# A change to a kernel

A Trainium2 kernel in Tile. Each change is traced through the code before it is run; then its result is given, and at the end why.

## The inputs

From the reference program:

~~~python
D_MODEL = 1024
BATCH = 1
SEQ = 2048
DEPTH = 1
CHUNK = 64
D_MIX = D_MODEL
M_WIDTH = D_MIX // 2
M_HEADS = 4
M_HEAD_DIM = M_WIDTH // M_HEADS
M_CONV = 4
F_WIDTH = D_MIX // 4
F_HEADS = 4
F_HEAD_DIM = F_WIDTH // F_HEADS
Q_BLOCK = 128
C_WIDTH = D_MIX - M_WIDTH - F_WIDTH
C_GROUPS = 4
C_KERNEL = 31
RMS_EPS = 1e-6
LN_EPS = 1e-5
IN_WIDTHS = (M_WIDTH, M_WIDTH, M_WIDTH, M_WIDTH, M_WIDTH, M_HEADS, M_HEADS,
             F_WIDTH, F_WIDTH, F_WIDTH, F_WIDTH, F_HEADS,
             C_WIDTH, C_WIDTH, C_WIDTH)
D_IN = 5 * M_WIDTH + 2 * M_HEADS + 4 * F_WIDTH + F_HEADS + 3 * C_WIDTH
kernel_name = "hybrid_mlstm_fox_conformer_adaln"
_first_inputs = setup_inputs
_narrow_inputs = setup_inputs
~~~

The reference program's inputs, by name, type and shape:

~~~text
x: float32 [1, 2048, 1024]
c: float32 [1, 1024]
norm_g: float32 [1, 1024]
w_ada: float32 [1, 1024, 3072]
b_ada: float32 [1, 3072]
w_in: float32 [1, 1024, 4364]
b_in: float32 [1, 4364]
m_conv_w: float32 [1, 4, 1024]
m_conv_b: float32 [1, 1024]
m_hn_g: float32 [1, 512]
c_dw_w: float32 [1, 31, 256]
c_dw_b: float32 [1, 256]
c_ln_g: float32 [1, 256]
c_ln_b: float32 [1, 256]
w_out: float32 [1, 1024, 1024]
final_g: float32 [1024]
~~~

## The kernel

This version passes the check below. Parts that the changes do not touch are left out, as marked.

~~~python
from contextlib import ExitStack
import concourse.bass as bass
import concourse.tile as tile
from concourse import mybir
from concourse.masks import make_identity
from concourse._compat import with_exitstack
F32 = mybir.dt.float32
F32R = mybir.dt.float32r
AF = mybir.ActivationFunctionType
ALU = mybir.AluOpType
AX = mybir.AxisListType
PSUM = bass.MemoryType.PSUM
DRAM = bass.MemoryType.DRAM
P = 128
S = 2048
D = 1024
KT = D // P
DIN = 4364
TB = 512
NB = S // TB
NTT = TB // P
H = 4
# ... lines 23 to 25 left out
MQ, MK, MV, MO, MZ, MI = 0, 512, 1024, 1536, 2048, 2560
FQ, FK, FV, FZ, FF = 2568, 2824, 3080, 3336, 3592
CA, CG, CZ = 3596, 3852, 4108
R_C, R_NG, R_BADA, R_BQK, R_BMZ, R_BFQ, R_BFZ, R_BCA = 0, 8, 16, 40, 48, 52, 56, 58
R_HN, R_MCB, R_MCW, R_DWB, R_LNG, R_LNB, R_END = 64, 68, 76, 108, 110, 112, 114
# ... lines 31 to 51 left out
):
    nc = tc.nc
    v, s, g, pe, dma = nc.vector, nc.scalar, nc.gpsimd, nc.tensor, nc.sync
    def dram(ap, offset, pattern):
        return bass.AP(tensor=ap.tensor, offset=offset, ap=pattern)
    def rows(ap, offset, n):
        return dram(ap, offset, [[P, n], [1, P]])
    def bcast(ap, offset, n):
        return dram(ap, offset, [[0, P], [1, n]])
    const = ctx.enter_context(tc.tile_pool(name="const", bufs=1))
# ... lines 62 to 68 left out
    nb_d = scratch.tile([H, S], F32, name="nb_d")
    rr_d = scratch.tile([NB, H, TB], F32, name="rr_d")
    ir_d = scratch.tile([NB, H, TB], F32, name="ir_d")
    ident = const.tile([P, P], F32, name="ident")
    make_identity(nc, ident)
    one = const.tile([P, 1], F32, name="one")
    g.memset(one, 1.0)
    nhalf = const.tile([P, 8], F32, name="nhalf")
    g.memset(nhalf, -0.5)
    cols = const.tile([P, R_END], F32, name="cols")
    colsh = const.tile([P, R_END], F32, name="colsh")
    colse = const.tile([P, 2], F32, name="colse")
    dww = const.tile([P, 62], F32, name="dww")
    gs = const.tile([P, KT], F32, name="gs")
    shift = const.tile([P, KT], F32, name="shift")
    csil = const.tile([P, KT], F32, name="csil")
    halo_m = const.tile([P, 8, 3], F32, name="halo_m")
    halo_c = const.tile([P, 2, 30], F32, name="halo_c")
    mcar = const.tile([H, 1], F32, name="mcar")
    ncar = const.tile([H, 1], F32, name="ncar")
# ... lines 89 to 95 stand in the diff
    hpool = left1.enter_context(tc.tile_pool(name="hpool", bufs=1))
    xpool = left1.enter_context(tc.tile_pool(name="xpool", bufs=2))
    ps1 = ExitStack()
    psp = ps1.enter_context(tc.tile_pool(name="psp", bufs=3, space=PSUM))
# ... lines 100 to 109 stand in the diff
            xt = xpool.tile([P, D], F32, name=f"x{b}_{tt}", tag="x", bufs=4)
            dma.dma_start(xt, x[0, b * TB + tt * P : b * TB + (tt + 1) * P, :])
            s2 = xpool.tile([P, 2], F32, name=f"s2{b}_{tt}", tag="s2", bufs=4)
            for n in range(2):
                sq = xpool.tile([P, TB], F32, name=f"sq{b}_{tt}{n}", tag="hf", bufs=2)
                s.activation(sq, xt[:, n * TB : (n + 1) * TB], AF.Square, accum_out=s2[:, n : n + 1])
            ss = xpool.tile([P, 1], F32, name=f"ss{b}_{tt}", tag="ss", bufs=4)
            v.tensor_tensor(ss, s2[:, 0:1], s2[:, 1:2], op=ALU.add)
            v.tensor_scalar(ss, ss, 1.0 / D, RMS_EPS, op0=ALU.mult, op1=ALU.add)
            g.tensor_tensor(ss, ss, nhalf[:, 0:1], op=ALU.pow)
            v.tensor_scalar(xt, xt, ss, None, op0=ALU.mult)
            xts.append(xt)
        hi, lo = [], []
        for k in range(KT):
            if pre is not None:
                pre(k)
            pt = psx.tile([P, 512], F32, name=f"xT{b}_{k}", tag="x")
            for tt in range(NTT):
# ... lines 128 to 135 stand in the diff
            lo.append(hl)
        return hi, lo
    def split_unit(name, pieces):
        width = sum(n for _, n in pieces)
        whs, wls = [], []
        for hf in range(2):
            wr = wraw.tile([P, 4, 268], F32, name=f"wr_{name}_{hf}", tag="wr")
            o = 0
            for col, n in pieces:
                dma.dma_start(
                    wr[:, :, o : o + n],
                    dram(w_in, hf * 4 * P * DIN + col, [[DIN, P], [P * DIN, 4], [1, n]]),
                )
                o += n
# ... lines 150 to 156 stand in the diff
            wls.append(wl)
        return whs, wls
# ... lines 159 to 173 stand in the diff
        useq.append((f"f1{b}", [(FK, 256)]))
    upos = [0]
    uready = []
    backlog = []
    stages = []
    def prefetch():
# ... lines 180 to 191 stand in the diff
    early = [1] * 3 + [0] * 3
    def proj_psum(name):
        if early:
            if early.pop():
                return psm.tile([P, 512], F32, name=name, tag="m")
        return psp.tile([P, 512], F32, name=name, tag="p")
    def mm_cm(name, w, h, m):
        ps = proj_psum(f"pc_{name}")
        cs = slice(m * P, (m + 1) * P)
        n = 0
        for k in range(KT):
            wh, wl = w[0][k // 4][:, k % 4, cs], w[1][k // 4][:, k % 4, cs]
            for a, r in ((wh, h[0][k]), (wh, h[1][k]), (wl, h[0][k])):
                pe.matmul(ps, a, r, start=(n == 0), stop=(n == 3 * KT - 1))
                n += 1
        return ps
    def mm_tm(name, w, h, tt, width):
        ps = proj_psum(f"pt_{name}")
        cs = slice(tt * P, (tt + 1) * P)
        n = 0
        for k in range(KT):
            wh, wl = w[0][k // 4][:, k % 4, 0:width], w[1][k // 4][:, k % 4, 0:width]
            for a, r in ((h[0][k], wh), (h[0][k], wl), (h[1][k], wh)):
                pe.matmul(ps[:, 0:width], a[:, cs], r, start=(n == 0), stop=(n == 3 * KT - 1))
                n += 1
        return ps
    def unit_v(b, h):
# ... lines 219 to 227 stand in the diff
                ps[:, 256:268].rearrange("p (a e) -> p a e", e=4),
                btok[:, 256:268].rearrange("p (a e) -> p a e", e=4),
                op=ALU.add,
            )
            vv = vf.rearrange("p (a b e) -> p a b e", b=2, e=64)
            vo = vs.rearrange("p (a b e) -> p a b e", b=2, e=128)
            hi = [vo[:, :, 0, 0:64], vo[:, :, 1, 64:128]]
            lo = [vo[:, :, 0, 64:128], vo[:, :, 1, 0:64]]
            for i in range(2):
                s.copy(hi[i], vv[:, :, i, :])
                v.tensor_tensor(lo[i], vv[:, :, i, :], hi[i].bitcast(F32), op=ALU.subtract)
            g.dma_start(v_d[b * NTT + tt], vs)
        return G
    def gates(b, G):
        xg = G.rearrange("p t (a e) -> p t a e", e=32)[:, :, 1:3, 0:4]
        ab = mpool.tile([P, NTT, 2, 4], F32, name=f"ab{b}", tag="ab", bufs=1)
        v.tensor_scalar(ab, xg, -1.0, None, op0=ALU.mult)
        v.tensor_tensor(ab, ab, xg, op=ALU.max)
        s.activation(ab, ab, AF.Exp, scale=-1.0)
        s.activation(ab, ab, AF.Ln, bias=one)
        v.tensor_scalar(xg, xg, 0.0, None, op0=ALU.min)
        v.tensor_tensor(xg, xg, ab, op=ALU.subtract)
        pg = psx.tile([P, 512], F32, name=f"pg{b}", tag="x")
        for tt in range(NTT):
            pe.transpose(pg[0:96, tt * P : (tt + 1) * P], G[:, tt, :], ident)
# ... lines 253 to 259 stand in the diff
        v.tensor_tensor_scan(nbr, o4.to_broadcast([H, TB]), pg[64:68, :], ncar, ALU.mult, ALU.subtract)
        v.tensor_copy(ncar, nbr[:, TB - 1 : TB])
        dma.dma_start(nb_d[:, b * TB : (b + 1) * TB], nbr)
        ones_c = o4.to_broadcast([H, P])
        for cc in range(NTT):
            sl = slice(cc * P, (cc + 1) * P)
            v.tensor_tensor_scan(br[:, sl], ones_c, pg[32:36, sl], 0.0, ALU.mult, ALU.add)
        ar = T2[0:4, :]
        v.tensor_tensor(ar, pg[0:4, :], br, op=ALU.subtract)
        v.tensor_copy(mp[:, 0:1], mcar)
        for cc in range(NTT):
            sl = slice(cc * P, (cc + 1) * P)
            last = cc * P + P - 1
            v.tensor_tensor_scan(rr[:, sl], ones_c, ar[:, sl], mp[:, cc : cc + 1], ALU.mult, ALU.max)
            v.tensor_tensor(mp[:, cc + 1 : cc + 2], br[:, last : last + 1], rr[:, last : last + 1], op=ALU.add)
        v.tensor_copy(mcar, mp[:, 4:5])
        v.tensor_scalar(nl, rr[:, P - 1 : TB : P], -1.0, None, op0=ALU.mult)
        v.tensor_tensor(br, br, rr, op=ALU.add)
        s.activation(T2[64:68, :], br, AF.Exp, scale=-1.0)
        for cc in range(NTT):
            sl = slice(cc * P, (cc + 1) * P)
            s.activation(ir[:, sl], rr[:, sl], AF.Exp, bias=mp[:, cc : cc + 1], scale=-1.0)
            s.activation(T2[32:36, sl], ar[:, sl], AF.Exp, bias=nl[:, cc : cc + 1], scale=1.0)
        dma.dma_start(rr_d[b], rr)
        dma.dma_start(ir_d[b], ir)
        pg2 = psx.tile([P, 512], F32, name=f"pg2{b}", tag="x")
        for tt in range(NTT):
            pe.transpose(pg2[:, tt * 96 : (tt + 1) * 96], T2[:, tt * P : (tt + 1) * P], ident[0:96, 0:96])
        gc = mpool.tile([P, NTT, 96], F32, name=f"gc{b}", tag="gc", bufs=2)
        v.tensor_copy(gc, pg2[:, 0 : NTT * 96].rearrange("p (t e) -> p t e", e=96))
        return gc
    def unit_fqk(b, h, which):
        w = load_unit(f"f{which}{b}")
        dst = (q_d, k_d)[which]
        for m in range(2):
            ps = mm_cm(f"f{which}{b}_{m}", w, h, m)
            qf = cpool.tile([P, 542], F32, name=f"qf{which}{b}{m}", tag="c")[:, 0:TB]
            if which == 0:
# ... lines 298 to 305 stand in the diff
            g.dma_start(dst[m, 1, :, b * TB : (b + 1) * TB], lo)
    def silu2(name, ps, bcol, pool, tag, bufs):
        f = cpool.tile([P, 542], F32, name=f"f_{name}", tag="c")[:, 0:TB]
        s.activation(f, ps, AF.Identity, bias=cols[:, bcol : bcol + 1])
        t = cpool.tile([P, 542], F32, name=f"t_{name}", tag="c")[:, 0:TB]
        s.activation(t, ps, AF.Tanh, bias=colsh[:, bcol : bcol + 1], scale=0.5)
        o = pool.tile([P, 542], F32, name=f"o_{name}", tag=tag, bufs=bufs)[:, 0:TB]
        v.scalar_tensor_tensor(o, t, 1.0, f, op0=ALU.add, op1=ALU.mult)
        return o
# ... lines 315 to 326 stand in the diff
        g.dma_start(yt_lo[row : row + P, b * TB : (b + 1) * TB], lo)
    def units_conv(b, h):
        wa = load_unit(f"ca{b}")
        av = []
        for m in range(2):
            ps = mm_cm(f"ca{b}_{m}", wa, h, m)
            f = cpool.tile([P, 542], F32, name=f"ca{b}_{m}", tag="c")
            s.activation(f[:, 0:TB], ps, AF.Identity, bias=cols[:, R_BCA + m : R_BCA + m + 1])
            av.append(f)
        wg = load_unit(f"cg{b}")
        accs = []
        for m in range(2):
            ps = mm_cm(f"cg{b}_{m}", wg, h, m)
            t = cpool.tile([P, 542], F32, name=f"tg{b}_{m}", tag="c")[:, 0:TB]
            s.activation(t, ps, AF.Tanh, bias=colsh[:, R_BCA + 2 + m : R_BCA + 3 + m], scale=0.5)
            u = cpool.tile([P, 542], F32, name=f"uc{b}_{m}", tag="c")
            g.tensor_copy(u[:, 0:30], halo_c[:, m, :])
            v.scalar_tensor_tensor(u[:, 30:542], t, 1.0, av[m][:, 0:TB], op0=ALU.add, op1=ALU.mult)
            g.tensor_copy(halo_c[:, m, :], u[:, TB : TB + 30])
            acc = cpool.tile([P, 542], F32, name=f"ac{b}_{m}", tag="c")[:, 0:TB]
            s.activation(acc, u[:, 0:TB], AF.Identity, bias=cols[:, R_DWB + m : R_DWB + m + 1],
                         scale=dww[:, m : m + 1])
            for j in range(1, 31):
                backlog.append(lambda acc=acc, u=u, i=2 * j + m, j=j: v.scalar_tensor_tensor(
                    acc, u[:, j : j + TB], dww[:, i : i + 1], acc, op0=ALU.mult, op1=ALU.add))
            accs.append(acc)
        return accs
    def conv_fin(b, h, accs):
        while backlog:
# ... lines 356 to 361 stand in the diff
            for tt in range(NTT):
                pe.transpose(pd[:, tt * P : (tt + 1) * P], accs[m][:, tt * P : (tt + 1) * P], ident)
            bs = cpool.tile([P, 8, 8], F32, name=f"bs{b}_{m}", tag="bs", bufs=2)
            for i in range(8):
                v.bn_stats(bs[:, i, 0:6], pd[:, i * 64 : (i + 1) * 64])
                v.bn_aggr(bs[:, i, 6:8], bs[:, i, 0:6])
            v.tensor_scalar(bs[:, :, 7], bs[:, :, 7], LN_EPS, None, op0=ALU.add)
            g.tensor_tensor(bs[:, :, 7], bs[:, :, 7], nhalf, op=ALU.pow)
            xt = cpool.tile([P, 542], F32, name=f"xtc{b}_{m}", tag="c")[:, 0:TB]
            xt3 = xt.rearrange("p (a e) -> p a e", e=64)
            v.tensor_tensor(xt3, pd.rearrange("p (a e) -> p a e", e=64),
                            bs[:, :, 6:7].to_broadcast([P, 8, 64]), op=ALU.subtract)
            v.tensor_tensor(xt3, xt3, bs[:, :, 7:8].to_broadcast([P, 8, 64]), op=ALU.mult)
            px = psx.tile([P, 512], F32, name=f"px{b}_{m}", tag="x")
            for tt in range(NTT):
                pe.transpose(px[:, tt * P : (tt + 1) * P], xt[:, tt * P : (tt + 1) * P], ident)
            xn = cpool.tile([P, 542], F32, name=f"xnc{b}_{m}", tag="c")[:, 0:TB]
            t = cpool.tile([P, 542], F32, name=f"tcv{b}_{m}", tag="c")[:, 0:TB]
            s.activation(t, px, AF.Tanh, bias=colsh[:, R_LNB + m : R_LNB + m + 1],
                         scale=colsh[:, R_LNG + m : R_LNG + m + 1])
# ... lines 382 to 390 left out
        for tt in range(NTT):
# ... lines 392 to 401 left out
        for tt in range(NTT):
# ... lines 403 to 408 left out
    def units_qk(b, h, hd):
        w = load_unit(f"qk{b}_{hd}")
        res = []
        for m in range(2):
# ... lines 413 to 418 left out
            acc = mpool.tile([P, TB], F32, name=f"am{b}_{hd}_{m}", tag="qk", bufs=4)
# ... lines 420 to 435 left out
    def mlstm(b, hd, q, k, v1, so, z, gc):
        nm = f"{b}_{hd}"
        j = hd % 2
        d = {}
        def big(tag, bufs):
            t = mpool.tile([P, TB], F32, name=f"{tag}{nm}", tag=tag, bufs=bufs)
            return t.rearrange("p (t e) -> p t e", e=P)
        def s0():
            E = big("E", 2)
            dma.dma_start(E, dram(rr_d, (b * H + hd) * TB, [[0, P], [P, NTT], [1, P]]))
            ib = big("ib", 2)
            dma.dma_start(ib, dram(ir_d, (b * H + hd) * TB, [[0, P], [P, NTT], [1, P]]))
            g.affine_select(out=E, in_=E, pattern=[[0, NTT], [1, P]], compare_op=ALU.is_ge,
                            fill=-NEG, base=0, channel_multiplier=-1)
            for cc in range(NTT):
                s.activation(E[:, cc, :], E[:, cc, :], AF.Exp, bias=gc[:, cc, hd : hd + 1], scale=-1.0)
            dec = mpool.tile([P, NTT], F32, name=f"dec{nm}", tag="dec", bufs=2)
            v.tensor_copy(dec, ib[:, :, P - 1])
            pk = psm.tile([P, 512], F32, name=f"pk{nm}", tag="m")
            for cc in range(NTT):
                pe.transpose(pk[:, cc * P : (cc + 1) * P], k[:, cc * P : (cc + 1) * P], ident)
            psT = psm.tile([P, 512], F32, name=f"psT{nm}", tag="m")
# ... lines 458 to 464 stand in the diff
            )
            v.scalar_tensor_tensor(E, psT.rearrange("p (t e) -> p t e", e=P), 0.25 * KS, E,
                                   op0=ALU.mult, op1=ALU.mult)
            v.scalar_tensor_tensor(ib, q.rearrange("p (t e) -> p t e", e=P), 0.5, ib,
                                   op0=ALU.mult, op1=ALU.mult)
            d.update(E=E, ib=ib, dec=dec, wk=wk)
        def s1():
            pu = [psm.tile([P, 512], F32, name=f"pu{nm}_{i}", tag="m") for i in range(2)]
            Cs = mpool.tile([P, 3, 129], F32, name=f"Cs{nm}", tag="Cs", bufs=2)
            for cc in range(NTT):
                pe.matmul(pu[cc // 3][:, (cc % 3) * 129 : (cc % 3 + 1) * 129], d["wk"][:, cc, :], v1[:, cc, j, :],
                          start=True, stop=True)
            cin = carry[hd]
            d["C"] = [cin] + [Cs[:, i, :] for i in range(3)]
            for cc in range(NTT - 1):
                v.scalar_tensor_tensor(Cs[:, cc, :], cin, d["dec"][:, cc : cc + 1],
                                       pu[0][:, cc * 129 : (cc + 1) * 129], op0=ALU.mult, op1=ALU.add)
                cin = Cs[:, cc, :]
            last = mpool.tile([P, 129], F32, name=f"car{nm}", tag=f"car{hd}", bufs=2)
            v.scalar_tensor_tensor(last, cin, d["dec"][:, 3:4], pu[1][:, 0:129], op0=ALU.mult, op1=ALU.add)
            carry[hd] = last
        def s2():
            hv = big("hv", 2)
# ... lines 488 to 506 left out
            for cc in range(NTT):
                v.tensor_scalar(hv[:, cc, :], hv[:, cc, :], st[:, cc, 6:7], st[:, cc, 0:1],
                                op0=ALU.subtract, op1=ALU.mult)
            d["hv"] = hv
        def s3():
            ph = psm.tile([P, 512], F32, name=f"ph{nm}", tag="m")
            for cc in range(NTT):
                pe.transpose(ph[:, cc * P : (cc + 1) * P], d["hv"][:, cc, :], ident)
            v.scalar_tensor_tensor(z, ph, colsh[:, R_HN + hd : R_HN + hd + 1], z, op0=ALU.mult, op1=ALU.mult)
            store_y(f"m{nm}", z, hd * P, b)
        return [s0, s1, s2, s3]
    def gate_row():
        gacc = xpool.tile([P, D], F32, name="gacc", tag="x", bufs=4)
        for k in range(KT):
            wt = xpool.tile([P, D], F32, name=f"wag{k}", tag="x", bufs=4)
            dma.dma_start(wt, dram(w_ada, k * P * 3 * D + 2 * D, [[3 * D, P], [1, D]]))
            if k == 0:
                v.tensor_scalar(gacc, wt, csil[:, 0:1], None, op0=ALU.mult)
            else:
# ... lines 526 to 540 stand in the diff
            (R_BFZ, b_in, FZ, 2), (R_BCA, b_in, CA, 6), (R_HN, m_hn_g, 0, 4),
            (R_MCB, m_conv_b, 0, 8), (R_MCW, m_conv_w, 0, 32), (R_DWB, c_dw_b, 0, 2),
# ... lines 543 to 558 stand in the diff
        v.tensor_tensor(csil, ct, cols[:, R_C : R_C + 8], op=ALU.mult)
        pta = psx.tile([P, 512], F32, name="pt_ada", tag="x")
        def ada_k(j):
            wt = apool.tile([P, KT, 2, P], F32, name=f"wa{j}", tag="wa", bufs=4)
            for i in range(2):
# ... lines 564 to 573 stand in the diff
                                   op0=ALU.add, op1=ALU.add)
            v.tensor_tensor(gs[:, j : j + 1], gs[:, j : j + 1], cols[:, R_NG + j : R_NG + j + 1], op=ALU.mult)
# ... lines 576 to 581 stand in the diff
    T2 = mpool.tile([96, TB], F32, name="T2", tag="T2", bufs=1)
    carry = [mpool.tile([P, 129], F32, name=f"car{i}", tag=f"car{i}", bufs=2) for i in range(H)]
    for t in G2 + [T2] + carry:
# ... lines 585 to 590 stand in the diff
            z = unit_z(b, h, pr)
# ... lines 592 to 599 stand in the diff
        conv_fin(b, h, accs)
        hn = hprep(b + 1) if b + 1 < NB else None
        unit_fqk(b, h, 0)
        unit_fqk(b, h, 1)
        h = hn
    while stages:
        stages.pop(0)()
    ps1.close()
    left1.close()
    right.close()
    fpool = ctx.enter_context(tc.tile_pool(name="fpool", bufs=2))
    opool = ctx.enter_context(tc.tile_pool(name="opool", bufs=2))
    wpool = ctx.enter_context(tc.tile_pool(name="wpool", bufs=1, side="right"))
    pss = ctx.enter_context(tc.tile_pool(name="pss", bufs=2, space=PSUM))
    pst = ctx.enter_context(tc.tile_pool(name="pst", bufs=2, space=PSUM))
# ... lines 615 to 644 stand in the diff
        nk = qd * TB + (pr + 1) * 256
        nch = qd + 1
        for qi in range(2):
            t0 = qd * TB + pr * 256 + qi * P
            nm = f"{qd}{hd}{pr}{qi}"
            qs = slice(pr * 256 + qi * P, pr * 256 + (qi + 1) * P)
            mx = fpool.tile([P, 16], F32, name=f"mx{nm}", tag="mx", bufs=6)
            Sc = []
            for ch in range(nch):
                W = min(TB, nk - ch * TB)
                Wq = W if ch < qd else W - P * (1 - qi)
                pq = pss.tile([P, 512], F32, name=f"pq{nm}{ch}", tag="s")
                pe.matmul(pq[:, 0:W], L["q", 0][:, qs], L["k", ch][:, 0:W], start=True, stop=False)
# ... lines 658 to 664 stand in the diff
                v.tensor_tensor_reduce(
                    Sb[:, 0:Wq], pq[:, 0:Wq], nb[:, 0:Wq], 1.0,
                    NEG if ch == 0 else mx[:, ch - 1 : ch], ALU.add, ALU.max, mx[:, ch : ch + 1])
                Sc.append((Sb, Wq))
                yield
            v.tensor_scalar(mx[:, 4:5], mx[:, qd : qd + 1], -1.0, None, op0=ALU.mult)
            for ch, (Sb, Wq) in enumerate(Sc):
                s.activation(Sb[:, 0:Wq], Sb[:, 0:Wq], AF.Exp, bias=mx[:, 4:5], accum_out=mx[:, 8 + ch : 9 + ch])
# ... lines 673 to 677 left out
            out_.append(([t for t, _ in Sc], mx))
    def fox_apply(qd, hp, hh, pr, L, Ps, sh):
        hd = hp * 2 + hh
        nk = qd * TB + (pr + 1) * 256
        n2 = nk // 256
        if hh == 0:
            sh["rt", pr] = fpool.tile([P, 2, P], F32, name=f"rt{qd}{hp}{pr}", tag="rt", bufs=4)
            sh["av", pr] = fpool.tile([P, 256], F32, name=f"av{qd}{hp}{pr}", tag="av", bufs=3)
        rt, yr = sh["rt", pr], sh["av", pr]
        for qi in range(2):
            v.tensor_copy(rt[:, qi, hh * 64 : (hh + 1) * 64], Ps[qi][1][:, 6:7].to_broadcast([P, 64]))
        pa = psa.tile([P, 512], F32, name=f"pa{qd}{hd}{pr}", tag="a")
        pend = []
        def av(k2, th, tl):
            for a in range(2):
                kk = k2 * 2 + a
                i = 1 - a if k2 == n2 - 1 else a
                w = L["v", kk // 4][:, kk % 4, :]
                pe.matmul(pa[:, 0:256], w, th[:, i, :], start=(kk == 0), stop=False)
                pe.matmul(pa[:, 0:256], w, tl[:, i, :], start=False, stop=(kk == nk // P - 1))
        for k2 in range(n2):
            diag = k2 == n2 - 1
            nm = f"{qd}{hd}{pr}{k2}"
            pt = pst.tile([P, 2, 256], F32, name=f"ptr{nm}", tag="t")
            for a in range(2):
                i = 1 - a if diag else a
                for qi in range(2):
                    if diag and a == 1 and qi == 0:
# ... lines 706 to 713 stand in the diff
                g.memset(th.bitcast(F32)[:, 0, 0:P], 0.0)
                g.memset(tl.bitcast(F32)[:, 0, 0:P], 0.0)
            s.copy(f(th), f(pt))
            v.tensor_tensor(f(tl), f(pt), f(th.bitcast(F32)), op=ALU.subtract)
            pend.append((k2, th, tl))
            if len(pend) > 2:
                av(*pend.pop(0))
            yield
        while pend:
            av(*pend.pop(0))
            yield
        r0, r1 = (0, 64) if hh == 0 else (64, 0)
        lo = fpool.tile([P, 256], F32, name=f"lo{qd}{hd}{pr}", tag="lo", bufs=2)
        s.copy(lo[r0 : r0 + 64, :], pa[r1 : r1 + 64, 0:256])
        v.tensor_tensor(yr[r0 : r0 + 64, :], pa[r0 : r0 + 64, 0:256], lo[r0 : r0 + 64, :], op=ALU.add)
        if hh == 1:
            pb = psa.tile([P, 512], F32, name=f"pb{qd}{hp}{pr}", tag="a")
            for qi in range(2):
# ... lines 732 to 739 stand in the diff
    ybs = {}
    def outproj(qd):
        for tt in range(NTT):
            t0 = qd * TB + tt * P
            nm = f"{qd}{tt}"
            yts = []
            for e, src in ((0, yt_hi), (1, yt_lo)):
                ya = opool.tile([P, 6, P], F32R, name=f"ya{nm}{e}", tag=f"ya{e}", bufs=2)
                g.dma_start(ya, dram(src, t0, [[S, P], [P * S, 6], [1, P]]))
                yts.append(ya)
            xt = opool.tile([P, D], F32, name=f"xo{nm}", tag="x")
            dma.dma_start(xt, x[0, t0 : t0 + P, :])
            def lhs(k, e):
                if 4 <= k < 6:
                    return ybs[qd, tt // 2, k - 4][e][:, (tt % 2) * P : (tt % 2 + 1) * P]
                return yts[e][:, k if k < 4 else k - 2, :]
            s2 = opool.tile([P, 2], F32, name=f"s2o{nm}", tag="s2", bufs=3)
            for n in range(2):
                ns = slice(n * 512, (n + 1) * 512)
                po = pso.tile([P, 512], F32, name=f"po{nm}{n}", tag="o")
# ... lines 760 to 769 left out
            v.tensor_tensor(ss, s2[:, 0:1], s2[:, 1:2], op=ALU.add)
            v.tensor_scalar(ss, ss, 1.0 / D, RMS_EPS, op0=ALU.mult, op1=ALU.add)
            g.tensor_tensor(ss, ss, nhalf[:, 0:1], op=ALU.pow)
            v.scalar_tensor_tensor(xt, xt, ss, fg, op0=ALU.mult, op1=ALU.mult)
            dma.dma_start(out[0, t0 : t0 + P, :], xt)
    items = [(qd, hp, hh, pr) for qd in range(NB) for hp in range(2) for hh in range(2) for pr in range(2)]
    L, SH = {}, {}
    def loads(i):
        if i < len(items):
            qd, hp, hh, pr = items[i]
            if pr == 0:
                L[qd, hp, hh] = {}
                fox_loads(qd, hp, hh, L[qd, hp, hh])
                if hh == 0:
                    z = cpool.tile([P, 542], F32, name=f"sfz{qd}{hp}", tag="c")[:, 0:TB]
                    dma.dma_start(z, sfz_d[hp * P : (hp + 1) * P, qd * TB : (qd + 1) * TB])
                    SH[qd, hp] = {"z": z}
    def scores(i):
        res = []
        if i >= len(items):
# ... lines 790 to 832 stand in the diff
def kernel(**inputs):
    import numpy as _np
    import concourse.bacc as _bacc
    import concourse.tile as _tile
    from concourse import mybir as _mybir
    from concourse.bass_utils import run_bass_kernel_spmd as _run
    nc = _bacc.Bacc("TRN2", target_bir_lowering=False, num_devices=1)
    arrays, args = {}, []
    for name in _INS:
        a = _np.ascontiguousarray(inputs[name])
        arrays[f"in_{name}_dram"] = a
        args.append(nc.dram_tensor(f"in_{name}_dram", a.shape, _mybir.dt.from_np(a.dtype), kind="ExternalInput").ap())
    for i, (shape, dtype) in enumerate(_OUTS):
        dt = _mybir.dt.from_np(_np.dtype(dtype))
        args.append(nc.dram_tensor(f"out_{i}_dram", shape, dt, kind="ExternalOutput").ap())
# ... lines 848 to 852 left out
~~~

## The check

Each version is built for the chip and then run in the instruction-level simulator with its race detector on. The run must end, and the outputs must be finite and agree with the reference within bounds. A version can fail by a data race, a semaphore race, a deadlock, NaN or inf, wrong values, a read of memory that it has not written, or a refusal by the build. The simulator fills memory that was never written with NaN and refuses most reads of bytes that still belong to an earlier tile. Tile gives a tile its slot at its first write; tiles of one tag take their slots in the order in which the code first writes them, while other ready work may be reordered; a deadlock over slots is found when the kernel is built.

## Change 1, to the kernel above

~~~diff
--- before.py
+++ after.py
@@ -89,7 +89,8 @@
     for t in (halo_m, halo_c, mcar, ncar):
         g.memset(t, 0.0)
     cpool = ctx.enter_context(tc.tile_pool(name="cpool", bufs=10))
-    gpool = ctx.enter_context(tc.tile_pool(name="gpool", bufs=1))
+    hhpool = ctx.enter_context(tc.tile_pool(name="hhpool", bufs=HHB))
+    spool = ctx.enter_context(tc.tile_pool(name="spool", bufs=4))
     left1 = ExitStack()
     wraw = left1.enter_context(tc.tile_pool(name="wraw", bufs=2))
     wsp = left1.enter_context(tc.tile_pool(name="wsp", bufs=3))
@@ -100,10 +101,10 @@
     psx = ps1.enter_context(tc.tile_pool(name="psx", bufs=2, space=PSUM))
     psm = ps1.enter_context(tc.tile_pool(name="psm", bufs=3, space=PSUM))
     btok = xpool.tile([P, 268 + 1024], F32, name="btok", tag="btok", bufs=1)
-    s.dma_start(btok[:, 0:256], bcast(b_in, FV, 256))
-    s.dma_start(btok[:, 256:264], bcast(b_in, MI, 8))
-    s.dma_start(btok[:, 264:268], bcast(b_in, FF, 4))
-    s.dma_start(btok[:, 268:1292], bcast(b_in, MV, 1024))
+    g.dma_start(btok[:, 0:256], bcast(b_in, FV, 256))
+    g.dma_start(btok[:, 256:264], bcast(b_in, MI, 8))
+    g.dma_start(btok[:, 264:268], bcast(b_in, FF, 4))
+    g.dma_start(btok[:, 268:1292], bcast(b_in, MV, 1024))
     def hprep(b, pre=None):
         xts = []
         for tt in range(NTT):
@@ -128,8 +129,8 @@
                 pe.transpose(pt[:, tt * P : (tt + 1) * P], xts[tt][:, k * P : (k + 1) * P], ident)
             hf = xpool.tile([P, TB], F32, name=f"hf{b}_{k}", tag="hf", bufs=2)
             s.activation(hf, pt, AF.Identity, bias=shift[:, k : k + 1], scale=gs[:, k : k + 1])
-            hh = hpool.tile([P, TB], F32R, name=f"hh{b}_{k}", tag="hh", bufs=HBUFS)
-            hl = hpool.tile([P, TB], F32R, name=f"hl{b}_{k}", tag="hl", bufs=HBUFS)
+            hh = hhpool.tile([P, TB], F32R, name=f"hh{b}_{k}", tag="hh")
+            hl = hpool.tile([P, TB], F32R, name=f"hl{b}_{k}", tag="hl", bufs=HLB)
             s.copy(hh, hf)
             v.tensor_tensor(hl, hf, hh.bitcast(F32), op=ALU.subtract)
             hi.append(hh)
@@ -150,7 +151,7 @@
             wh = wsp.tile([P, 4, 268], F32R, name=f"wh_{name}_{hf}", tag="wh")
             wl = wsp.tile([P, 4, 268], F32R, name=f"wl_{name}_{hf}", tag="wl")
             s.copy(wh[:, :, 0:width], wr[:, :, 0:width])
-            (v, g)[hf].tensor_tensor(
+            g.tensor_tensor(
                 wl[:, :, 0:width], wr[:, :, 0:width], wh.bitcast(F32)[:, :, 0:width], op=ALU.subtract
             )
             whs.append(wh)
@@ -159,15 +160,14 @@
     useq = []
     for b in range(NB):
         useq.append((f"v{b}", [(FV, 256), (MI, 8), (FF, 4)]))
+        useq.append((f"ca{b}", [(CA, 256)]))
+        useq.append((f"cg{b}", [(CG, 256)]))
         for pr in range(2):
             useq.append((f"mv{b}_{pr}", [(MV + 256 * pr, 256)]))
             useq.append((f"mo{b}_{pr}", [(MO + 256 * pr, 256)]))
             for hd in (2 * pr, 2 * pr + 1):
                 useq.append((f"qk{b}_{hd}", [(MQ + P * hd, P), (MK + P * hd, P)]))
             useq.append((f"mz{b}_{pr}", [(MZ + 256 * pr, 256)]))
-            if pr == 0:
-                useq.append((f"ca{b}", [(CA, 256)]))
-                useq.append((f"cg{b}", [(CG, 256)]))
         useq.append((f"fz{b}", [(FZ, 256)]))
         useq.append((f"cz{b}", [(CZ, 256)]))
         useq.append((f"f0{b}", [(FQ, 256)]))
@@ -180,12 +180,14 @@
         if upos[0] < len(useq):
             uready.append((useq[upos[0]][0], split_unit(*useq[upos[0]])))
             upos[0] += 1
+    def run_stage():
+        if stages:
+            stages.pop(0)()
     def load_unit(name):
         prefetch()
-        for _ in range(min(8, len(backlog))):
+        for _ in range(min(6, len(backlog))):
             backlog.pop(0)()
-        if stages:
-            stages.pop(0)()
+        run_stage()
         nm, w = uready.pop(0)
         assert nm == name
         return w
@@ -219,9 +221,9 @@
         w = load_unit(f"v{b}")
         G = G2[b % 2]
         for tt in range(NTT):
-            vs = mpool.tile([P, H * P], F32R, name=f"vs{b}{tt}", tag="sph", bufs=3)
+            vs = spool.tile([P, H * P], F32R, name=f"vs{b}{tt}", tag="sph")
             ps = mm_tm(f"v{b}_{tt}", w, h, tt, 268)
-            vf = mpool.tile([P, 256], F32, name=f"vf{b}_{tt}", tag="vf", bufs=2)
+            vf = cpool.tile([P, 542], F32, name=f"vf{b}_{tt}", tag="c")[:, 0:256]
             v.tensor_tensor(vf, ps[:, 0:256], btok[:, 0:256], op=ALU.add)
             v.tensor_tensor(
                 G[:, tt, :].rearrange("p (a e) -> p a e", e=32)[:, :, 0:4],
@@ -253,7 +255,7 @@
         o4 = one[0:H, 0:1]
         nbr, br, rr, ir = [
             mpool.tile([P, TB], F32, name=f"gr{tg}{b}", tag=tg, bufs=n)[0:H, :]
-            for tg, n in (("wk", 1), ("E", 2), ("hv", 2), ("ib", 2))
+            for tg, n in (("wk", 2), ("E", 2), ("hv", 2), ("ib", 2))
         ]
         mp = mpool.tile([H, 8], F32, name=f"mp{b}", tag="mp", bufs=2)
         nl = mpool.tile([H, 4], F32, name=f"nl{b}", tag="nl", bufs=2)
@@ -298,8 +300,8 @@
                 s.activation(qf, ps, AF.Identity, bias=colse[:, m : m + 1], scale=0.125)
             else:
                 s.activation(qf, ps, AF.Identity, bias=cols[:, R_BFQ + 2 + m : R_BFQ + 3 + m])
-            hi = mpool.tile([P, TB], F32R, name=f"qh{which}{b}{m}", tag="sph", bufs=3)
-            lo = mpool.tile([P, TB], F32R, name=f"ql{which}{b}{m}", tag="spl", bufs=2)
+            hi = spool.tile([P, TB], F32R, name=f"qh{which}{b}{m}", tag="sph")
+            lo = spool.tile([P, TB], F32R, name=f"ql{which}{b}{m}", tag="spl")
             s.copy(hi, qf)
             v.tensor_tensor(lo, qf, hi.bitcast(F32), op=ALU.subtract)
             g.dma_start(dst[m, 0, :, b * TB : (b + 1) * TB], hi)
@@ -315,12 +317,14 @@
     def unit_fz(b, h):
         w = load_unit(f"fz{b}")
         for m in range(2):
+            if m == 1:
+                run_stage()
             ps = mm_cm(f"fz{b}_{m}", w, h, m)
             o = silu2(f"fz{b}_{m}", ps, R_BFZ + m, cpool, "c", 10)
             dma.dma_start(sfz_d[m * P : (m + 1) * P, b * TB : (b + 1) * TB], o)
     def store_y(name, yv, row, b):
-        hi = mpool.tile([P, TB], F32R, name=f"yh_{name}", tag="sph", bufs=3)
-        lo = mpool.tile([P, TB], F32R, name=f"yl_{name}", tag="spl", bufs=2)
+        hi = spool.tile([P, TB], F32R, name=f"yh_{name}", tag="sph")
+        lo = spool.tile([P, TB], F32R, name=f"yl_{name}", tag="spl")
         s.copy(hi, yv)
         v.tensor_tensor(lo, yv, hi.bitcast(F32), op=ALU.subtract)
         g.dma_start(yt_hi[row : row + P, b * TB : (b + 1) * TB], hi)
@@ -356,6 +360,8 @@
             backlog.pop(0)()
         wz = load_unit(f"cz{b}")
         for m in range(2):
+            if m == 1:
+                run_stage()
             ps = mm_cm(f"cz{b}_{m}", wz, h, m)
             cz = silu2(f"cz{b}_{m}", ps, R_BCA + 4 + m, cpool, "c", 10)
             pd = psx.tile([P, 512], F32, name=f"pd{b}_{m}", tag="x")
@@ -458,7 +464,7 @@
             for cc in range(NTT):
                 sl = slice(cc * P, (cc + 1) * P)
                 pe.matmul(psT[:, sl], k[:, sl], q[:, sl], start=True, stop=True)
-            wk = big("wk", 1)
+            wk = big("wk", 2)
             v.scalar_tensor_tensor(
                 wk, pk.rearrange("p (t e) -> p t e", e=P), 0.5 * KS,
                 gc[:, :, 32 + hd : 33 + hd].to_broadcast([P, NTT, P]), op0=ALU.mult, op1=ALU.mult,
@@ -526,15 +532,18 @@
                 v.scalar_tensor_tensor(gacc, wt, csil[:, k : k + 1], gacc, op0=ALU.mult, op1=ALU.add)
         ones = xpool.tile([P, P], F32, name="ones", tag="hf", bufs=2)
         g.memset(ones, 1.0)
-        gate_b = gpool.tile([P, D], F32, name="gate_b")
-        dma.dma_start(gate_b, bcast(b_ada, 2 * D, D))
+        gts = []
         for n in range(2):
+            gt = hhpool.tile([P, 512], F32, name=f"gate{n}", tag="hh")
+            dma.dma_start(gt, bcast(b_ada, 2 * D + n * 512, 512))
             pg = psx.tile([P, 512], F32, name=f"pt_gate{n}", tag="x")
             pe.matmul(pg, ones, gacc[:, n * 512 : (n + 1) * 512], start=True, stop=True)
-            v.tensor_tensor(gate_b[:, n * 512 : (n + 1) * 512], pg, gate_b[:, n * 512 : (n + 1) * 512], op=ALU.add)
-        return gate_b
+            v.tensor_tensor(gt, pg, gt, op=ALU.add)
+            gts.append(gt)
+        return gts
     with tc.tile_pool(name="ada", bufs=4, side="right") as apool:
-        r1 = apool.tile([P, P], F32, name="r1", tag="r1", bufs=1)
+        r1 = apool.tile([R_BQK, P], F32, name="r1", tag="r1", bufs=1)
+        r3 = apool.tile([R_END - R_BQK, P], F32, name="r3", tag="r3", bufs=1)
         pieces = [
             (R_C, c, 0, 8), (R_NG, norm_g, 0, 8), (R_BADA, b_ada, 0, 24),
             (R_BQK, b_in, MQ, 8), (R_BMZ, b_in, MZ, 4), (R_BFQ, b_in, FQ, 4),
@@ -543,16 +552,15 @@
             (R_LNG, c_ln_g, 0, 2), (R_LNB, c_ln_b, 0, 2),
         ]
         for r, ap, off, n in pieces:
-            s.dma_start(r1[r : r + n, :], rows(ap, off, n))
+            if r < R_BQK:
+                dma.dma_start(r1[r : r + n, :], rows(ap, off, n))
+            else:
+                g.dma_start(r3[r - R_BQK : r - R_BQK + n, :], rows(ap, off, n))
         r2 = apool.tile([62, P], F32, name="r2", tag="r2", bufs=1)
-        s.dma_start(r2, rows(c_dw_w, 0, 62))
+        g.dma_start(r2, rows(c_dw_w, 0, 62))
         pt = psx.tile([P, 512], F32, name="pt_cols", tag="x")
-        pe.transpose(pt[:, 0:R_END], r1[0:R_END, :], ident[0:R_END, 0:R_END])
-        pe.transpose(pt[:, 256:318], r2, ident[0:62, 0:62])
-        v.tensor_copy(cols, pt[:, 0:R_END])
-        v.tensor_scalar(colsh, pt[:, 0:R_END], 0.5, None, op0=ALU.mult)
-        v.tensor_scalar(dww, pt[:, 256:318], 0.5, None, op0=ALU.mult)
-        v.tensor_scalar(colse, cols[:, R_BFQ : R_BFQ + 2], 0.125, None, op0=ALU.mult)
+        pe.transpose(pt[:, 0:R_BQK], r1, ident[0:R_BQK, 0:R_BQK])
+        v.tensor_copy(cols[:, 0:R_BQK], pt[:, 0:R_BQK])
         ct = apool.tile([P, KT], F32, name="ct", tag="ct", bufs=1)
         s.activation(ct, cols[:, R_C : R_C + 8], AF.Tanh, scale=0.5)
         v.tensor_scalar(ct, ct, 0.5, 0.5, op0=ALU.mult, op1=ALU.add)
@@ -564,10 +572,13 @@
                 dma.dma_start(wt[:, :, i, :], dram(w_ada, i * D + j * P, [[3 * D, P], [P * 3 * D, KT], [1, P]]))
             acc = apool.tile([P, 2, P], F32, name=f"wacc{j}", tag="wacc", bufs=2)
             v.tensor_scalar(acc, wt[:, 0], csil[:, 0:1], None, op0=ALU.mult)
-            for k in range(1, KT):
+            for k in range(1, KD):
                 v.scalar_tensor_tensor(acc, wt[:, k], csil[:, k : k + 1], acc, op0=ALU.mult, op1=ALU.add)
             for i in range(2):
-                pe.matmul(pta[:, 2 * j + i : 2 * j + i + 1], acc[:, i, :], one, start=True, stop=True)
+                pc = pta[:, 2 * j + i : 2 * j + i + 1]
+                for k in range(KD, KT):
+                    pe.matmul(pc, wt[:, k, i, :], csil[:, k : k + 1], start=(k == KD), stop=False)
+                pe.matmul(pc, acc[:, i, :], one, start=False, stop=True)
             r = R_BADA + j
             v.tensor_tensor(shift[:, j : j + 1], pta[:, 2 * j : 2 * j + 1], cols[:, r : r + 1], op=ALU.add)
             v.scalar_tensor_tensor(gs[:, j : j + 1], pta[:, 2 * j + 1 : 2 * j + 2], cols[:, r + 8 : r + 9], one,
@@ -576,6 +587,13 @@
             if j == 0:
                 prefetch()
         h = hprep(0, ada_k)
+        pt = psx.tile([P, 512], F32, name="pt_cols2", tag="x")
+        pe.transpose(pt[:, R_BQK:R_END], r3, ident[0 : R_END - R_BQK, 0 : R_END - R_BQK])
+        pe.transpose(pt[:, 256:318], r2, ident[0:62, 0:62])
+        v.tensor_copy(cols[:, R_BQK:R_END], pt[:, R_BQK:R_END])
+        v.tensor_scalar(colsh, cols, 0.5, None, op0=ALU.mult)
+        v.tensor_scalar(dww, pt[:, 256:318], 0.5, None, op0=ALU.mult)
+        v.tensor_scalar(colse, cols[:, R_BFQ : R_BFQ + 2], 0.125, None, op0=ALU.mult)
     right = ExitStack()
     mpool = right.enter_context(tc.tile_pool(name="mpool", bufs=2, side="right"))
     G2 = [mpool.tile([P, NTT, 96], F32, name=f"G{i}", tag=f"G{i}", bufs=1) for i in range(2)]
@@ -585,6 +603,7 @@
         g.memset(t, 0.0)
     for b in range(NB):
         gc = gates(b, unit_v(b, h))
+        accs = units_conv(b, h)
         for pr in range(2):
             v1, so = units_vo(b, h, pr)
             qks = [units_qk(b, h, 2 * pr + j) for j in range(2)]
@@ -592,8 +611,6 @@
             ml = [mlstm(b, 2 * pr + j, *qks[j], v1, so, z[j], gc) for j in range(2)]
             for st2 in zip(*ml):
                 stages.append(lambda st2=st2: [f() for f in st2])
-            if pr == 0:
-                accs = units_conv(b, h)
         unit_fz(b, h)
         if b == NB - 1:
             gate_b = gate_row()
@@ -615,30 +632,33 @@
     psa = ctx.enter_context(tc.tile_pool(name="psa", bufs=2, space=PSUM))
     pso = ctx.enter_context(tc.tile_pool(name="pso", bufs=2, space=PSUM))
     fg = wpool.tile([P, D], F32, name="fg")
-    dma.dma_start(fg, bcast(final_g, 0, D))
     wo_hi, wo_lo = [], []
-    for k in range(KT):
+    def prep_out(k):
+        if k == 0:
+            dma.dma_start(fg, bcast(final_g, 0, D))
         wr = opool.tile([P, D], F32, name=f"wor{k}", tag="x")
         dma.dma_start(wr, w_out[0, k * P : (k + 1) * P, :])
-        v.tensor_tensor(wr, wr, gate_b, op=ALU.mult)
+        for n in range(2):
+            ns = slice(n * 512, (n + 1) * 512)
+            v.tensor_tensor(wr[:, ns], wr[:, ns], gate_b[n], op=ALU.mult)
         wh = wpool.tile([P, D], F32R, name=f"woh{k}")
         wl = wpool.tile([P, D], F32R, name=f"wol{k}")
         s.copy(wh, wr)
-        g.tensor_tensor(wl, wr, wh.bitcast(F32), op=ALU.subtract)
+        v.tensor_tensor(wl, wr, wh.bitcast(F32), op=ALU.subtract)
         wo_hi.append(wh)
         wo_lo.append(wl)
     def fox_loads(qd, hp, hh, dst):
         hd = hp * 2 + hh
         for e in range(2):
-            t = fpool.tile([P, TB], F32R, name=f"q{qd}{hd}{e}", tag=f"q{e}", bufs=2)
+            t = hhpool.tile([P, TB], F32R, name=f"q{qd}{hd}{e}", tag="hh")
             g.dma_start(t, dram(q_d, ((hp * 2 + e) * P + hh * 64) * S + qd * TB, [[0, 2], [S, 64], [1, TB]]))
             dst["q", e] = t
         for ch in range(qd + 1):
             nt = cpool.tile([P, 542], F32, name=f"n{qd}{hd}{ch}", tag="c")[:, 0:TB]
             dma.dma_start(nt, dram(nb_d, hd * S + ch * TB, [[0, P], [1, TB]]))
-            kt = fpool.tile([P, TB], F32R, name=f"k{qd}{hd}{ch}", tag="K", bufs=5)
+            kt = hhpool.tile([P, TB], F32R, name=f"k{qd}{hd}{ch}", tag="hh")
             g.dma_start(kt, dram(k_d, (hp * 2 * P + hh * 64) * S + ch * TB, [[P * S, 2], [S, 64], [1, TB]]))
-            vt = fpool.tile([P, NTT, P], F32R, name=f"v{qd}{hd}{ch}", tag="V", bufs=5)
+            vt = hhpool.tile([P, TB], F32R, name=f"v{qd}{hd}{ch}", tag="hh").rearrange("p (t e) -> p t e", e=P)
             g.dma_start(vt, v_d[ch * NTT : (ch + 1) * NTT, :, hd * P : (hd + 1) * P].rearrange("t p e -> p t e"))
             dst["n", ch], dst["k", ch], dst["v", ch] = nt, kt, vt
     def fox_scores(qd, hd, pr, L, out_):
@@ -658,7 +678,7 @@
                 pe.matmul(pq[:, 0:W], L["q", 1][:, qs], L["k", ch][:, 0:W], start=False, stop=True)
                 nb = L["n", ch]
                 if ch == qd:
-                    nb = cpool.tile([P, 542], F32, name=f"nd{nm}", tag="c")[:, 0:TB]
+                    nb = fpool.tile([P, TB], F32, name=f"nd{nm}", tag="nd", bufs=2)
                     g.affine_select(out=nb[:, 0:Wq], in_=L["n", ch][:, 0:Wq], pattern=[[-1, Wq]],
                                     compare_op=ALU.is_ge, fill=NEG, base=t0 - ch * TB, channel_multiplier=1)
                 Sb = fpool.tile([P, TB], F32, name=f"S{nm}{ch}", tag="S", bufs=12)
@@ -706,8 +726,8 @@
                         continue
                     kk = (k2 * 2 + a) * P
                     pe.transpose(pt[:, i, qi * P : (qi + 1) * P], Ps[qi][0][kk // TB][:, kk % TB : kk % TB + P], ident)
-            th = fpool.tile([P, 2, 256], F32R, name=f"th{nm}", tag="th", bufs=4)
-            tl = fpool.tile([P, 2, 256], F32R, name=f"tl{nm}", tag="tl", bufs=4)
+            th = fpool.tile([P, 2, 256], F32R, name=f"th{nm}", tag="th", bufs=3)
+            tl = fpool.tile([P, 2, 256], F32R, name=f"tl{nm}", tag="tl", bufs=3)
             o = P if diag else 0
             f = lambda t: t.rearrange("p a e -> p (a e)")[:, o:512]
             if diag:
@@ -732,8 +752,11 @@
                 pe.matmul(pb[:, qi * P : (qi + 1) * P], rt[:, qi, :], ident, start=True, stop=True)
             v.scalar_tensor_tensor(yr, pb[:, 0:256], 0.5, yr, op0=ALU.mult, op1=ALU.mult)
             v.tensor_tensor(yr, yr, sh["z"][:, pr * 256 : (pr + 1) * 256], op=ALU.mult)
-            yh = fpool.tile([P, 256], F32R, name=f"ybh{qd}{hp}{pr}", tag="ybh", bufs=6)
-            yl = fpool.tile([P, 256], F32R, name=f"ybl{qd}{hp}{pr}", tag="ybl", bufs=6)
+            if pr == 0:
+                sh["y"] = (spool.tile([P, TB], F32R, name=f"ybh{qd}{hp}", tag="sph"),
+                           spool.tile([P, TB], F32R, name=f"ybl{qd}{hp}", tag="spl"))
+            ps_ = slice(pr * 256, (pr + 1) * 256)
+            yh, yl = sh["y"][0][:, ps_], sh["y"][1][:, ps_]
             s.copy(yh, yr)
             v.tensor_tensor(yl, yr, yh.bitcast(F32), op=ALU.subtract)
             ybs[qd, pr, hp] = (yh, yl)
@@ -790,43 +813,64 @@
             return iter(()), res
         qd, hp, hh, pr = items[i]
         return fox_scores(qd, hp * 2 + hh, pr, L[qd, hp, hh], res), res
+    DEPTH = (4, 2, 1, 1)
+    nst = [2 * (it[0] + 1) for it in items]
+    gens, ress = {}, {}
+    nload = [0]
+    def advance(i):
+        while nload[0] < len(items) and nload[0] <= i + 2:
+            loads(nload[0])
+            nload[0] += 1
+        if i < len(items) and i not in gens:
+            gens[i], ress[i] = scores(i)
+    advance(0)
+    for _ in gens[0]:
+        pass
+    cur = [1]
     fill = []
-    loads(0)
-    gen, res = scores(0)
-    for _ in gen:
-        pass
+    fill_left = [0]
+    credit = 0.0
     for i, (qd, hp, hh, pr) in enumerate(items):
-        loads(i + (2 if pr == 0 else 1))
-        gen, nres = scores(i + 1)
-        nA = 0 if i + 1 >= len(items) else 2 * (items[i + 1][0] + 1)
-        nB = (qd * TB + (pr + 1) * 256) // 256 + 2
+        nB = qd * 2 + pr + 3
+        if i < KT:
+            prep_out(i)
+        todo = 0
+        last = min(i + DEPTH[qd], len(items) - 1)
+        advance(last)
+        for n in range(cur[0], last + 1):
+            advance(n)
+            todo += nst[n]
         nF = 0
         if fill:
-            left = sum(2 * ((items[n][0] * 2 + items[n][3] + 1) + 2) for n in range(i, (qd + 1) * 8)) / 2
+            left = sum(items[n][0] * 2 + items[n][3] + 3 for n in range(i, (qd + 1) * 8))
             nF = fill_left[0] * nB / left
         a = f = 0.0
-        for step, _ in enumerate(fox_apply(qd, hp, hh, pr, L[qd, hp, hh], res, SH[qd, hp])):
-            a += nA / nB
+        for _ in fox_apply(qd, hp, hh, pr, L[qd, hp, hh], ress[i], SH[qd, hp]):
+            a += todo / nB
             f += nF / nB
             while a >= 1.0 - 1e-9:
-                next(gen, None)
                 a -= 1.0
+                while cur[0] <= last and next(gens[cur[0]], 1) == 1:
+                    cur[0] += 1
             while f >= 1.0 - 1e-9:
                 if next(fill[0], 1) is None:
                     fill_left[0] -= 1
                 f -= 1.0
-        for _ in gen:
-            pass
-        res = nres
+        while cur[0] <= last:
+            for _ in gens[cur[0]]:
+                pass
+            cur[0] += 1
         if i % 8 == 7:
             if fill:
                 for _ in fill.pop(0):
                     pass
             fill.append(outproj(qd))
-            fill_left = [NTT * 16]
+            fill_left[0] = NTT * 16
     for _ in fill.pop(0):
         pass
-HBUFS = 12
+KD = 6
+HHB = 14
+HLB = 9
 _INS = ['x', 'c', 'norm_g', 'w_ada', 'b_ada', 'w_in', 'b_in', 'm_conv_w', 'm_conv_b', 'm_hn_g',
         'c_dw_w', 'c_dw_b', 'c_ln_g', 'c_ln_b', 'w_out', 'final_g']
 _OUTS = [((1, 2048, 1024), 'float32')]
~~~

### Trace

1. Hunks in order.
 - Pools: `gpool` goes; `hhpool` (14 slots) and `spool` (4 per tag) come.
 - `btok` loads move to the gpsimd queue.
 - `hh` uses `hhpool`; `hl` has 9 slots (12 before).
 - Both `wl` subtractions run on gpsimd.
 - `useq` puts `ca`, `cg` after `v`.
 - `run_stage` is split out; the backlog quota is 6.
 - `vs`, `qh/ql`, `yh/yl` use `spool`; `vf` uses cpool tag `c`; `wk` has 2 slots.
 - fz and cz run a stage at m == 1.
 - The gate becomes two [128,512] tiles in tag `hh`.
 - `r1` is split at row 40 into `r1` and `r3`; the second half of the constants comes after `hprep(0)`.
 - `ada_k` sends k = 6, 7 through PE.
 - `units_conv` runs before the pr loop.
 - `prep_out` is spread over items 0 to 7.
 - fox q/k/v use tag `hh`; `nd` is in fpool; th/tl have 3 slots; yb tiles are in `spool`.
 - The score driver looks 4, 2, 1, 1 items ahead.

2. Space, phase 1. hh+hl were 24×2048 = 49152 bytes and are now 14×2048 + 9×2048 = 47104. `gpool` frees 4096. `spool` adds 16384 against 10240 removed. `vf` frees 2048 and `wk` adds 2048. The net is exactly zero. The ada pool gains one 512-byte row tile; its visible content (`wa` 32 KiB and small tiles) is modest.

3. Space, phase 2. Added: 28672 + 16384 + 4096 (`nd`) = 49152. Removed: q 8192, K and V 20480, ybh/ybl 12288, th/tl 4096, gpool 4096 = 49152. The net is again zero.

4. Is every constant written before its read? `r1` holds rows 0–39 (8 + 8 + 24). `r3` pieces are 8, 4, 4, 2, 6, 4, 8, 32, 2, 2, 2 = 74 = R_END − 40, without a hole. The transpose gives [128,74] in `pt[:, 40:114]`, with the identity 74×74. `ada_k(7)` reads cols 23 and 31, and `cols[:, 8+j]`, all below 40. `colsh`, `dww` and `colse` are first used in unit_fqk, silu2 and conv, after `hprep(0)`. `v.tensor_scalar(colsh, cols, ...)` reads columns 0–39 from the first copy and 40–113 from the second. Nothing is unwritten.

5. Accumulation in `pta`. For column 2j+i: k = 6 has `start=(k == KD)` true, k = 7 start false, then `acc` with `start=False, stop=True`. The sum is 0..5 through `acc`·one plus 6 and 7 through csil, which equals the old sum. Suspicion: can the i = 1 start come before the i = 0 final matmul? The Trainium skill (PSUM page) says a start clears the written bits of the whole bank in its quadrants, so the late matmul would overwrite its partial sum. The i = 0 final waits on VectorE's `acc`, while the i = 1 start has its operands at once, so this is a real temptation for a reordering scheduler. Tile tracks accesses by bank, however: two TensorE accesses of one bank of a tensor keep queue order. All six matmuls of one j name the single tile `pta`, so code order holds, and PE completes matmuls in issue order. The next j starts behind the same bank. This rests on bank tracking rather than on disjoint columns. Operands are fp32 SBUF, 128 columns stationary and 1 moving: legal.

6. psx slots: pt_cols, pta, then xT0_0..7 in the other slot. xT0_k is drained by shift k, and shift k needs only pta. pt_cols2 follows. No cycle.

7. `hl` with 9 slots. hprep(1) finds 8 of hprep(0) live; hl1_0 takes slot 9 and hl1_1 waits for hl0_0. Its last readers are the `unit_fqk(b, h, 1)` matmuls, traced later. Do those need anything the stalled hprep holds? It holds hf (2), psx (2) and x tiles. unit_fqk uses psp, `c`, wsp, wraw and spool. None is shared, and the last stage ran in cz. The matmuls may run ahead, and the slot is freed.

8. Unit order: calls go v, ca, cg, then mv, mo, qk, qk, mz twice, then fz, cz, f0, f1. useq matches, so `assert nm == name` holds. Backlog: 60 entries, 11 loads × 6 = 66 from mv0 to fz; `while backlog` closes any rest. The u and acc tiles hold 4 of 10 `c` slots, and the queued vector ops need only u, acc and dww, so waiting `c` tiles get released.

9. Stages. pr 0 pushes 4; they pop at mv1, mo1, qk2, qk3. pr 1 pushes 4; they pop at fz load, fz m = 1, cz load, cz m = 1. So all 8 finish before `gates(b+1)` takes tags wk, E, hv, ib. Formerly s0 and s1 ran at ca/cg; now units_vo for pr 1 writes v1 while s1 and s2 of pr 0 are still to be traced, and so while s2 is. Python references keep the tiles apart, and a slot wait would need s1/s2 only; s1 uses psm, Cs and car. The slot counts in units_vo and the body of s2 are left out, so this cannot be closed completely. q and k are released in s0, before units_qk of pr 1.

10. spool in phase 2. yb tiles (qd,0), (qd,1) live until outproj(qd), which is drained at i%8 == 7 of the next qd. By then (qd+1,0) and (qd+1,1) exist: 4 tiles per tag, 4 slots. Both halves are written, at pr 0 and pr 1, and lhs slices within 256 columns.

11. Driver, first trip: advance(0) loads items 0–2, groups 0 and 1, 8 hh tiles with 2 gates. i = 0: last = 4, loads up to item 6, groups 2 and 3: 16 + 2 = 18 against 14. Group 3 waits for group 0, freed by scores 1 and apply 1, which use nothing of group 3. The gates are freed by prep_out(7), which touches only opool, wpool and gate tiles. i = 7: last = 11, scores 8–11 want 16 S tiles plus 2 of item 7 against 12; the 13th waits on apply 7, then apply 8, whose S tiles precede. mx (6) behaves alike: item 10 waits for apply 7. i = 8: last = 10 with cur = 12, so todo = 0. At qd 3 a group needs 10 hh of 14, an item 8 S of 12. i = 31: last = 31, cur = 32, no generator needed. Every wait points to an earlier item, so no cycle forms.

12. `next(..., 1) == 1`: a yield gives None, exhaustion gives 1 and moves cur. ress[i] is complete, as cur exceeds i. th/tl: after three appends av(0) is traced, before the fourth th, so 3 slots suffice.

13. prep_out runs for i < 8; outproj(0) is first stepped at i = 8, so fg, wo_hi and wo_lo are full. The halves multiply by `gate_b[n]`, the same values. `c` in phase 2 holds n and z: 4 + z and neighbours, in load order, within 10.

14. Weighing. No fault is found. The riskiest new access is the split accumulation in `pta`, closed by same-bank queue order on the one tile. Second is the shifted stage timing against unseen slot counts in units_vo, where a slot deadlock would be the failure. The forecast is a pass.

Verdict before the run: it passes the check (chance of passing: 83 in 100).

### Result

The version passed the check.

## Why change 1 passed

A near version deadlocked:

~~~text
DeadlockException: Deadlock detected!
Tile nd3100_13177 (needed by I-13178, InstTensorScalarAffineSelect from kernel.py::682) is waiting for a slot of tag 'c' of pool 'cpool' (bufs=10); all of that tag's slots are held by n310_12637, n311_12643, n312_12649, n313_12655, n320_13057, n321_13063, n322_13069, n323_13075, sfz30_12287, sfz31_13081.
Tile pq31011_13242 (needed by I-13243, InstMatmult from kernel.py::677) is waiting for a slot of tag 's' of pool 'pss' (bufs=2); all of that tag's slots are held by pq31003_13174, pq31010_13223.
[cut]
~~~

From that version to this one:

~~~diff
--- before.py
+++ after.py
@@ -679,5 +679,5 @@
                 nb = L["n", ch]
                 if ch == qd:
-                    nb = cpool.tile([P, 542], F32, name=f"nd{nm}", tag="c")[:, 0:TB]
+                    nb = fpool.tile([P, TB], F32, name=f"nd{nm}", tag="nd", bufs=2)
                     g.affine_select(out=nb[:, 0:Wq], in_=L["n", ch][:, 0:Wq], pattern=[[-1, Wq]],
                                     compare_op=ALU.is_ge, fill=NEG, base=t0 - ch * TB, channel_multiplier=1)
@@ -727,6 +727,6 @@
                     kk = (k2 * 2 + a) * P
                     pe.transpose(pt[:, i, qi * P : (qi + 1) * P], Ps[qi][0][kk // TB][:, kk % TB : kk % TB + P], ident)
-            th = fpool.tile([P, 2, 256], F32R, name=f"th{nm}", tag="th", bufs=4)
-            tl = fpool.tile([P, 2, 256], F32R, name=f"tl{nm}", tag="tl", bufs=4)
+            th = fpool.tile([P, 2, 256], F32R, name=f"th{nm}", tag="th", bufs=3)
+            tl = fpool.tile([P, 2, 256], F32R, name=f"tl{nm}", tag="tl", bufs=3)
             o = P if diag else 0
             f = lambda t: t.rearrange("p a e -> p (a e)")[:, o:512]
~~~

The riskiest place is tag `c` of `cpool`, 10 slots, when qd is 3. `advance(i)` loads through `i + 2`, and `DEPTH` 1 makes `last` 26 at i = 25, so item 28 is loaded before item 26 is scored. The tag then holds n310 to n313, n320 to n323, sfz30 and sfz31: exactly ten.

The near version took `nd` from that tag as an eleventh. `nd3100` precedes the last reads of the n31 tiles, in the qi = 1 and pr = 1 scores. The n32 tiles await later scores, and both z tiles await applies. None can go first. That cycle is what the message prints; the `pss` wait is likely its consequence.

Here `nb = fpool.tile([P, TB], F32, name=f"nd{nm}", tag="nd", bufs=2)` gives the masked tile its own two slots, released by each `v.tensor_tensor_reduce`. The 4096 bytes come from th and tl at 3 slots, enough because `av` is called once `len(pend) > 2`.

The original also took `nd` from `c`. Its `loads(i + (2 if pr == 0 else 1))` loaded a group twice, and the early copy had no reader, so its slots likely came free. The `nload` counter removed that.

The deciding rule, one slot per live tile at first write in code order, comes from the check's text and the message.

On a chip. No chip run of this version is shown, and a pass in the simulator leaves that open.

The trace in hindsight. The outcome was right, but the trace passed over the real reason. Step 13 decided tag `c` with "4 + z and neighbours, in load order, within 10". The peak is two groups of four n tiles plus two z tiles: 8 + 2 = 10, with no slot to spare. Step 3 counted `nd` only as 4096 bytes, and step 11 followed hh, S and mx but never `c`. The byte sums, the hh count of 18 against 14, the 60 backlog entries and the th/tl count hold on recount. Step 9 rested partly on left-out slot counts in units_vo and s2; the pass settles that no slot deadlock arises there. It also settles step 5's accumulation in the simulator only. Step 5's reason holds: between two TensorE accesses of one bank of a tile Tile gives queue order only, but in code order, so bank tracking keeps the second start behind the first group's last matmul. Step 14 repeats that reason.

To carry over. When score or load lookahead is deepened, count every live tile of each shared tag at the largest qd, temporaries such as `nd` included. Check whether a temporary must be written before the long-lived tiles filling the tag can be released.
